# A change to a kernel

A Trainium2 kernel in Tile. Each change is traced through the code before it is run; then its result is given, and at the end why.

## The inputs

From the reference program:

~~~python
D_MODEL = 1024
BATCH = 1
SEQ = 256
DEPTH = 2
N_MIXERS = 4
GROUP_WIDTH = D_MODEL // N_MIXERS
HEAD_DIM = 64
N_HEADS = GROUP_WIDTH // HEAD_DIM
D_FF = ((8 * D_MODEL // 3 + 127) // 128) * 128
CONV_WIDTH = 3
CHUNK = 128
ROPE_BASE = 10000.0
RET_DECAY_EXP0 = 5
RWKV_W_RANK = 32
RWKV_A_RANK = 32
RWKV_G_RANK = 64
RWKV_COLS = 3 * GROUP_WIDTH + 2 * RWKV_W_RANK + 2 * RWKV_A_RANK + RWKV_G_RANK
MLSTM_COLS = 4 * GROUP_WIDTH + 4 * N_HEADS
P_TOTAL = 3 * GROUP_WIDTH + 4 * GROUP_WIDTH + RWKV_COLS + MLSTM_COLS
RMS_EPS = 1e-6
RWKV_GN_EPS = 64e-5
kernel_name = 'hybrid_parallel_mixer_encoder'
_first_inputs = setup_inputs
_narrow_inputs = setup_inputs
~~~

The reference program's inputs, by name, type and shape:

~~~text
x: float32 [1, 256, 1024]
norm_g: float32 [2, 6, 1024]
ffn_w_gate: float32 [2, 2, 1024, 2816]
ffn_w_up: float32 [2, 2, 1024, 2816]
ffn_w_down: float32 [2, 2, 2816, 1024]
w_in: float32 [2, 1024, 3792]
w_out: float32 [2, 1024, 1024]
conv_w: float32 [2, 3, 256]
conv_b: float32 [2, 256]
ret_decay_logit: float32 [2, 2, 4]
rwkv_mu: float32 [2, 960]
rwkv_w0: float32 [2, 2, 256]
rwkv_w2: float32 [2, 2, 32, 256]
rwkv_a0: float32 [2, 2, 256]
rwkv_a2: float32 [2, 2, 32, 256]
rwkv_g2: float32 [2, 64, 256]
rwkv_k_k: float32 [2, 256]
rwkv_k_a: float32 [2, 256]
rwkv_r_k: float32 [2, 4, 64]
rwkv_ln_w: float32 [2, 256]
rwkv_ln_b: float32 [2, 256]
mlstm_i_bias: float32 [2, 2, 4]
mlstm_f_bias: float32 [2, 2, 4]
mlstm_norm_w: float32 [2, 256]
~~~

## The kernel

This version passes the check below. Parts that the changes do not touch are left out, as marked.

~~~python
from contextlib import ExitStack, contextmanager, nullcontext
import numpy as np
import concourse.bass as bass
import concourse.tile as tile
from concourse import mybir
from concourse._compat import with_exitstack
F32 = mybir.dt.float32
F32R = mybir.dt.float32r
BF16 = mybir.dt.bfloat16
AF = mybir.ActivationFunctionType
ALU = mybir.AluOpType
AX = mybir.AxisListType
PSUM = bass.MemoryType.PSUM
P = 128
S = 256
D = 1024
DEPTH = 2
DFF = 2816
NFB = DFF // P
H = 4
HD = 64
L = 64
RMS_EPS = 1e-6
GN_EPS = 64e-5
EMH = 0.6065306597126334
_CSPEC = [
# ... lines 27 to 29 left out
_COFF = {}
# ... lines 31 to 34 left out
NCST = _o
# ... lines 36 to 59 left out
def _rel():
    d = np.arange(384)[None] - np.arange(P)[:, None] - 128
    return np.concatenate([np.maximum(d, 0), np.maximum(-d, 0)], 1).astype(np.float32)
_PSPEC = [
# ... lines 64 to 66 left out
_POFF = {}
# ... lines 68 to 71 left out
NPAR = _o
_Z = {"cb": 0, "cc": 256, "ch": 512, "rq": 768, "rk": 1024, "rv": 1280, "rg": 1536, "zw": 1792,
      "mq": 2752, "mk": 3008, "mv": 3264, "mo": 3520, "mi": 3776, "mf": 3784}
def _rng(a, n):
    return list(range(a, a + n))
def _blocks():
    zw = _Z["zw"]
    wl, al, gl = zw + 768, zw + 832, zw + 896
    b = [_rng(zw + 128 * i, 128) for i in range(6)]
    b.append(_rng(wl, 64) + _rng(al, 32) + _rng(_Z["mi"], 8) + [-1] * 24)
    b.append(_rng(gl, 64) + _rng(al + 32, 32) + _rng(_Z["mf"], 8) + [-1] * 24)
    return b
@with_exitstack
def tile_encoder(ctx: ExitStack, tc: tile.TileContext, x_in, wffn, win, wout, gains, params, idn, cst, rel, out, dbg=None):
    nc = tc.nc
    dbg = dbg or {}
    kp = ctx.enter_context(tc.tile_pool(name="kp", bufs=1))
    rawp = ctx.enter_context(tc.tile_pool(name="rawp", bufs=4))
    wp = ctx.enter_context(tc.tile_pool(name="wp", bufs=8))
    bigp = ctx.enter_context(tc.tile_pool(name="bigp", bufs=1))
    sp = ctx.enter_context(tc.tile_pool(name="sp", bufs=2))
    ps = ctx.enter_context(tc.tile_pool(name="ps", bufs=1, space=PSUM))
    PD, PA, PY = 2, 2, 3
    V, A, G, T = nc.vector, nc.scalar, nc.gpsimd, nc.tensor
    def tt(out, a, b, op, eng=V):
        eng.tensor_tensor(out=out, in0=a, in1=b, op=op)
    def mul(out, a, b, eng=V):
        tt(out, a, b, ALU.mult, eng)
    def add(out, a, b, eng=V):
        tt(out, a, b, ALU.add, eng)
    def sub(out, a, b, eng=V):
        tt(out, a, b, ALU.subtract, eng)
    def ts(out, a, s1, op0, s2=None, op1=None):
        if op1 is None:
            V.tensor_scalar(out=out, in0=a, scalar1=s1, scalar2=None, op0=op0)
        else:
            V.tensor_scalar(out=out, in0=a, scalar1=s1, scalar2=s2, op0=op0, op1=op1)
    def stt(out, a, s, b, op0, op1):
        V.scalar_tensor_tensor(out=out, in0=a, scalar=s, in1=b, op0=op0, op1=op1)
    def act(out, a, f, **kw):
        return A.activation(out, a, f, **kw)
    def red(out, a, op=ALU.add):
        V.tensor_reduce(out=out, in_=a, axis=AX.X, op=op)
    def f(a):
        return a.bitcast(F32)
    def k4(shape, dt=F32, name="k4"):
        return bigp.tile(shape, dt, tag="k4", bufs=13, name=name)
    def m4(shape, dt=F32, name="m4"):
        return bigp.tile(shape, dt, tag="m4", bufs=13, name=name)
    def w4(shape, dt=F32R, name="w4"):
        return wp.tile(shape, dt, tag="w4", name=name)
    def s2(name, shape=(P, 2, S), dt=F32):
        return sp.tile(list(shape), dt, tag="s2", bufs=6, name=name)
    def s1(name, shape=(P, S), dt=F32):
        return sp.tile(list(shape), dt, tag="s1", bufs=4, name=name)
    def a1(name, shape=(P, S), dt=F32):
        return sp.tile(list(shape), dt, tag="a1", bufs=3, name=name)
    def dump(name, ap):
        if name in dbg:
            nc.sync.dma_start(out=dbg[name], in_=ap)
    x = [[kp.tile([P, 512], F32, name=f"x{tk}{h}") for h in range(2)] for tk in range(2)]
    def load_x(tk, h):
        nc.sync.dma_start(out=x[tk][h], in_=x_in[tk * P:(tk + 1) * P, h * 512:(h + 1) * 512])
    ident = kp.tile([P, P], F32, name="ident")
    lg = kp.tile([P, DEPTH, 16], F32, name="lg")
    nhalf = kp.tile([P, 8], F32, name="nhalf")
    G.memset(nhalf, -0.5)
    misc = kp.tile([P, 3], F32, name="misc")
# ... lines 140 to 142 left out
    C = kp.tile([P, NCST], F32, name="C")
    pair = kp.tile([P, 8], F32R, name="pair")
    par, dv = {}, {}
    def c_(n):
        o, w = _COFF[n]
        return C[:, o:o + w]
    SB = [[kp.tile([P, 2, 2, L], F32, name=f"SB{d}{i}") for i in range(2)] for d in range(2)]
# ... lines 150 to 152 left out
    def p_(l, n):
        o, w = _POFF[n]
        return par[l][:, o:o + w]
    def load_small(l):
# ... lines 157 to 167 left out
        t = par[l] = sp.tile([P, NPAR], F32, tag="par", bufs=1, name=f"par{l}")
        nc.sync.dma_start(out=t, in_=params[l])
        t = dv[l] = sp.tile([P, 30], F32, tag="dv", bufs=2, name=f"dv{l}")
# ... lines 171 to 176 left out
    @contextmanager
    def held(*ins):
        with ExitStack() as c:
            for i in ins:
                c.enter_context(tc.issue_after(i.ins))
            yield
    class Stream:
        def __init__(self, dram, name, hold=None, first=False, order=None):
            self.hold, self.first, self.order = hold or {}, first, order
            self.dram, self.name, self.i, self.n = dram, name, 0, dram.shape[1] // 1024
            self.raw = None
        def next(self, pool=None):
            r = rawp.tile([P, 1024], F32, tag="raw", name=f"{self.name}raw{self.i}")
            n = 2 if self.first and self.i < 2 else 1
            for c in range(n):
                o, w = (self.order[self.i] if self.order else self.i) * 1024, 1024 // n
                self.dma = nc.sync.dma_start(out=r[:, c * w:(c + 1) * w], in_=self.dram[:, o + c * w:o + (c + 1) * w])
            if self.first and self.i == 1:
                load_x(1, 0)
                load_x(1, 1)
            new = pool or (w4, w4)
            hi = new[0]([P, 1024], F32R, name=f"{self.name}hi{self.i}")
            lo = new[1]([P, 1024], F32R, name=f"{self.name}lo{self.i}")
            n = 2 if self.i < SPLITC else 1
            with held(*self.hold.get(self.i, ())):
                for c in range(n):
                    cs = slice(c * 1024 // n, (c + 1) * 1024 // n)
                    act(hi[:, cs], r[:, cs], AF.Copy)
                    sub(lo[:, cs], r[:, cs], f(hi[:, cs]))
            self.i += 1
            return hi, lo
    TERMS = ((0, 0), (0, 1), (1, 0))
    def gain(l, i):
        t = k4([P, D], name=f"gain{l}_{i}")
        nc.scalar.dma_start(out=t, in_=gains[l, i:i + 1, :].broadcast_to([P, D]))
        return t
    def rstd(ms, n, name):
        r = sp.tile([P, 8], F32, tag="rstd", bufs=4, name=name)
        tt(r[:, 0:n], ms, nhalf[:, 0:n], ALU.pow, G)
        return r
    def new_xt(l, i):
        new = m4 if i == 2 else k4
        return [new([P, 2, 2, S], F32R, name=f"XT{l}_{i}{q}") for q in range(4)]
    def xt(XT, k, a):
        return XT[k // 2][:, k % 2, a, :]
    def xt2(XT, k):
        return XT[k // 2][:, k % 2, :, :]
    def norm_t(XT, g, tk, tag, hold=()):
        st = sp.tile([P, 3], F32, tag="st", bufs=4, name="st")
        xg = k4([P, D], name="xg")
        for h in range(2):
            hs = slice(h * 512, (h + 1) * 512)
            jk = sp.tile([P, 512], BF16, tag="jk", bufs=1, name="jk")
            with held(*hold):
                act(jk, x[tk][h], AF.Square, scale=1.0 / 32.0, accum_out=st[:, h:h + 1])
            if h == 1:
                stt(st[:, 2:3], st[:, 0:1], RMS_EPS, st[:, 1:2], ALU.add, ALU.add)
                r = rstd(st[:, 2:3], 1, "r_n")
            mul(xg[:, hs], x[tk][h], g[:, hs])
        scaled = V.tensor_scalar(out=xg[:, 0:512], in0=xg[:, 0:512], scalar1=r[:, 0:1], scalar2=None, op0=ALU.mult)
        scaled2 = act(xg[:, 512:1024], xg[:, 512:1024], AF.Copy, scale=r[:, 0:1])
        def turn():
            for q in range(2):
                part(q)
            return (scaled, scaled2), ends
        ends = []
        def part(q):
            pt = ps.tile([P, 4, P], F32, tag=tag, bufs={"d": PD, "a": PA, "y": PY}[tag], name="pt")
            for k in range(4):
                T.transpose(pt[:, k, :], xg[:, (q * 4 + k) * P:(q * 4 + k + 1) * P], ident)
            for j in range(2):
                t = XT[2 * q + j]
                hi, src = t[:, :, 0, tk * P:(tk + 1) * P], pt[:, 2 * j:2 * j + 2, :]
                ends[:] = (act(hi, src, AF.Copy),
                           V.tensor_tensor(out=t[:, :, 1, tk * P:(tk + 1) * P], in0=src, in1=f(hi), op=ALU.subtract))
        return turn
    def norm_first(XT, gT, tk, hold=()):
        st = sp.tile([P, 3], F32, tag="st", bufs=4, name="st")
        xs = k4([P, D], name="xs")
        for h in range(2):
            jk = sp.tile([P, 512], BF16, tag="jk", bufs=1, name="jk")
            with held(*hold):
                act(jk, x[tk][h], AF.Square, scale=1.0 / 32.0, accum_out=st[:, h:h + 1])
        stt(st[:, 2:3], st[:, 0:1], RMS_EPS, st[:, 1:2], ALU.add, ALU.add)
        r = rstd(st[:, 2:3], 1, "r_n")
        scaled = V.tensor_scalar(out=xs[:, 0:512], in0=x[tk][0], scalar1=r[:, 0:1], scalar2=None, op0=ALU.mult)
        act(xs[:, 512:1024], x[tk][1], AF.Copy, scale=r[:, 0:1])
        def turn():
            pts = [ps.tile([P, 4, P], F32, tag="y", bufs=PY, name="pt") for i in range(2)]
            for k in range(8):
                T.transpose(pts[k % 2][:, k // 2, :], xs[:, k * P:(k + 1) * P], ident)
            for k in range(8):
                hi, lo = (xt(XT, k, a)[:, tk * P:(tk + 1) * P] for a in range(2))
                src, gk = pts[k % 2][:, k // 2, :], gT[:, k:k + 1]
                ends[:] = (act(hi, src, AF.Copy, scale=gk),
                           V.scalar_tensor_tensor(out=lo, in0=src, scalar=gk, in1=f(hi), op0=ALU.mult, op1=ALU.subtract))
            return (scaled,), ends
        ends = []
        return turn
    def resid(g, yt, tk, half, store):
        c = 2.0 if half else 1.0
        st = sp.tile([P, 3], F32, tag="st3", bufs=4, name="st3")
        for h in range(2):
            jk = sp.tile([P, 512], BF16, tag="jk", bufs=1, name="jk")
            act(jk, yt[h], AF.Square, scale=c / 32.0, accum_out=st[:, h:h + 1])
        yg = k4([P, D], name="yg")
        mul(yg[:, 0:512], yt[0], g[:, 0:512])
        stt(st[:, 2:3], st[:, 0:1], c * c * RMS_EPS, st[:, 1:2], ALU.add, ALU.add)
        r = rstd(st[:, 2:3], 1, "r_y")
        mul(yg[:, 512:1024], yt[1], g[:, 512:1024])
        for i, c in enumerate((slice(0, 512), slice(512, 768), slice(768, 1024)) if store else (slice(0, 512), slice(512, 1024))):
            xs = x[tk][c.start // 512][:, c.start % 512:c.start % 512 + c.stop - c.start]
            stt(xs, yg[:, c], r[:, 0:1], xs, ALU.mult, ALU.add)
            if store:
                (nc.scalar if i == 1 else nc.sync).dma_start(out=out[tk * P:(tk + 1) * P, c], in_=xs)
    def ytiles(name):
        return [[ps.tile([P, 512], F32, tag="a" if a and b and PY < 4 else "y", bufs=PA if a and b and PY < 4 else PY, name=f"{name}_{a}{b}") for b in range(2)] for a in range(2)]
    def rowgemm(yt, hT, wd, tk, first, last):
        for i, (a, b) in enumerate(TERMS):
            for h in range(2):
                T.matmul(yt[h], lhsT=hT[:, a, tk * P:(tk + 1) * P], rhs=wd[b][:, h * 512:(h + 1) * 512],
                         start=first and i == 0, stop=last and i == 2)
    def colgemm_y(dst, w, XT, hold=None):
        n = 0
        for k in range(8):
            for a, b in TERMS:
                with tc.issue_after(hold.ins) if hold and n == 0 else nullcontext():
                    T.matmul(dst, lhsT=w[a][:, k * P:(k + 1) * P], rhs=xt(XT, k, b), start=n == 0, stop=n == 23)
                n += 1
            if k % KD == KD - 1:
                yield 0.32 * KD
    TA, TB, TC, SG = 4, 2, 5, 2
    NPRO, NEPI, SPLITC, WARM, W_FIN, ZW = 3, 7, 4, 6, 6.0, 2
    RATIO, RATIO2, W_PREP, W_INV, GRAIN, R1, R2, WQ, QG, KD = 0.8, 0.6, 8, 12, 0.8, 1.4, 1.2, 0.12, 8, 2
    def ffn(hold, l, j, XT, before2, ahead, after, first, last, mix_next):
        st = Stream(wffn[l, j], f"f{l}{j}_", hold, first)
        ws, hts, nb = {}, {}, [0]
        def fetch_ab(fb):
            new = (m4, m4) if fb == 2 or (fb == 1 and hold is None) else None
            ws[fb] = [st.next(new), st.next(new)]
        def fetch_d(fb):
            n = fb - (NFB - NEPI)
            new = (k4, m4)
            if n >= 0 and not last:
                if mix_next:
                    new = (m4, m4) if n < 4 else (k4, m4) if n == 4 else (k4, k4)
                else:
                    new = (k4, m4) if n < 3 else (m4, m4)
            ws[fb].append(st.next(new))
        def new_ht(fb):
            if fb >= NFB - 3:
                hts[fb] = sp.tile([P, 2, S], F32R, tag="d2", bufs=3, name="hT")
            else:
                hts[fb] = s2("hT", dt=F32R)
        def half_block(fb, tk, inside=None):
            wa, wb = ws[fb][:2]
            pg = ps.tile([P, 2, P], F32, tag="d", bufs=PD, name="pgh")
# ... lines 334 to 346 left out
        def half_fin(fb, tk, h):
            ph = ps.tile([P, P], F32, tag="o", bufs=1, name="ph")
            T.transpose(ph, h, ident)
            hT = hts[fb]
            act(hT[:, 0, tk * P:(tk + 1) * P], ph, AF.Copy)
            sub(hT[:, 1, tk * P:(tk + 1) * P], ph, f(hT[:, 0, tk * P:(tk + 1) * P]))
        def block(fb, inside=None):
            wa, wb = ws[fb][:2]
            gu = []
            for u in range(2):
                tag = "ddo"[nb[0] % 3]
                nb[0] += 1
                pg = ps.tile([P, 2, S], F32, tag=tag, bufs={"d": PD, "o": 1}[tag], name="pg")
# ... lines 360 to 380 left out
        def rows(fbs, tk):
            for h in range(2):
                for fb in fbs:
                    for i, (a, b) in enumerate(TERMS):
                        ins = T.matmul(y[tk][h], lhsT=hts[fb][:, a, tk * P:(tk + 1) * P], rhs=ws[fb][2][b][:, h * 512:(h + 1) * 512],
                                       start=fb == 0 and i == 0, stop=fb == NFB - 1 and i == 2)
            return ins
        halves = 2 if first else NPRO
        turn = None
        hh = []
        for fb in range(NPRO):
# ... lines 392 to 400 left out
        for fb in range(NPRO):
# ... lines 402 to 429 left out
        for fb in range(fb0, NFB - 4):
# ... lines 431 to 442 left out
        for fb in range(NFB - 3, NFB):
# ... lines 444 to 447 left out
        for fb in range(NFB - 4, NFB - 1):
            rows([fb], 0)
        end0 = rows([NFB - 1], 0)
        turn = after(0, y[0])
        with held(end0):
            for n, fb in enumerate(range(NFB - NEPI, NFB - SG)):
                rows([fb], 1)
                if n == TA and turn:
                    turn()
            rows(range(NFB - SG, NFB), 1)
        return y, {2: done[1:], 3: done[1:]}, mid
    def split_out(dst, src_ps):
        act(dst[:, 0], src_ps, AF.Copy)
        sub(dst[:, 1], src_ps, f(dst[:, 0]))
    def mixers(hold, l, XT, before2, ahead, after):
        st = Stream(win[l], f"i{l}_", hold, order=_rng(0, 14) + _rng(16, 8) + _rng(14, 2) + _rng(24, 6))
        D_ = dv[l]
        PR = lambda n: p_(l, n)
        def vg(before2):
            pv = [ps.tile([P, 512], F32, tag="d", bufs=PD, name=f"pvg{i}") for i in range(2)]
            ws = [st.next() for j in range(4)]
            turn = before2()
            for n in range(16):
                tk, k = divmod(n, 8)
                if n == 8:
                    turn()
                w = ws[k // 2]
                for i, (a, b) in enumerate(TERMS):
                    T.matmul(pv[tk], lhsT=xt(XT, k, a)[:, tk * P:(tk + 1) * P],
                             rhs=w[b][:, (k % 2) * 512:(k % 2 + 1) * 512], start=k == 0 and i == 0, stop=k == 7 and i == 2)
            return pv
        def vg_y():
            pv = [ps.tile([P, 512], F32, tag="d", bufs=PD, name=f"pvh{i}") for i in range(2)]
            pvh.extend(pv)
            for j in range(4):
                w = st.next()
                for tk in range(2):
                    for k in (2 * j, 2 * j + 1):
                        for i, (a, b) in enumerate(TERMS):
                            T.matmul(pv[tk], lhsT=xt(XT, k, a)[:, tk * P:(tk + 1) * P],
                                     rhs=w[b][:, (k % 2) * 512:(k % 2 + 1) * 512], start=k == 0 and i == 0, stop=k == 7 and i == 2)
                        yield 0.64
        pvh = []
        pv = vg(before2)
        v1 = sp.tile([P, 2, H, HD + 1], F32, tag="v1", bufs=1, name="v1")
        G.memset(v1[:, :, :, HD:HD + 1], 1.0)
        og = sp.tile([P, 2, 256], F32, tag="og", bufs=1, name="og")
        for tk in range(2):
# ... lines 496 to 498 left out
        yT = [None] * 4
        def new_yt(m):
            yT[m] = (k4 if m == 2 else m4)([P, 2, 2, S], F32R, name=f"yT{l}_{m}")
        zs2 = [k4([P, 4, S], name=f"zs{i}") for i in range(2)]
        z_last = []
        def zblock(b, w=None):
            for t in zblock_y(b, w):
                pass
        def zblock_y(b, w=None):
            zb = zs2[b // 4][:, b % 4, :]
            pz = ps.tile([P, 512], F32, tag="d", bufs=PD, name="pz")
            yield from colgemm_y(pz[:, 0:S], w or st.next(), XT)
            z_act = act(zb, pz[:, 0:S], AF.Copy, scale=D_[:, b:b + 1])
            for o, i in ((slice(1, S), slice(0, S - 1)), (slice(0, S - 1), slice(1, S))):
                z_stt = V.scalar_tensor_tensor(out=zb[:, o], in0=pz[:, i], scalar=D_[:, 8 + b:9 + b], in1=zb[:, o],
                                               op0=ALU.mult, op1=ALU.add)
            z_last[:] = z_act, z_stt
# ... lines 516 to 519 left out
        def headsum(dst, a):
            for tk in range(2):
                for p in range(2):
                    T.matmul(dst[:, tk, 2 * p:2 * p + 2], lhsT=a[:, p, tk * P:(tk + 1) * P], rhs=c_("bd")[:, 0:65:64],
                             start=tk == 0 and p == 0, stop=True, skip_group_check=True)
        def headspread(dst, r):
            for p in range(2):
                for tk in range(2):
                    for h in range(2):
                        T.matmul(dst[half[h], p, tk * P:(tk + 1) * P], lhsT=r[:, tk, 2 * p + h:2 * p + h + 1].broadcast_to([P, 64]),
                                 rhs=ident, start=p == 0 and tk == 0, stop=True, skip_group_check=True)
# ... lines 531 to 536 left out
        Fw, gT, Mrow, mi, lf = gA[:, 0], gA[:, 1, 0], gB[:, 0:2], gB[:, 2], gB[:, 3]
# ... lines 538 to 546 left out
        def some(n):
            for i in range(n):
                next(z0, None)
        for d in range(2):
            pw = ps.tile([P, 2, S], F32, tag="y", bufs=PY, name="pw")
            pa = ps.tile([P, 2, S], F32, tag="y", bufs=PY, name="pa")
# ... lines 553 to 559 left out
            if d == 0:
                pn = ps.tile([P, 2, 4], F32, tag="y", bufs=PY, name="pn")
                headsum(pn, sq)
                rk = sp.tile([P, 2, 4], F32, tag="rk", bufs=1, name="rk")
                ts(rk, pn, 1048576.0, ALU.mult, 1048576e-24, ALU.max)
                tt(rk, rk, nhalf.rearrange("p (a b) -> p a b", a=2), ALU.pow, G)
            for p in range(2):
                dst = lwt[:, 2 * d + p, :] if d == 0 else lwt[:, 2 * d + p, ::-1]
                act(dst, pw[:, p, :], AF.Tanh, scale=0.5, bias=D_[:, 16 + 2 * d + p:17 + 2 * d + p])
            for p in range(2):
                act(tha[:, 2 * d + p, :], pa[:, p, :], AF.Tanh, scale=0.5, bias=D_[:, 20 + 2 * d + p:21 + 2 * d + p])
        sgl = s1("sgl")
        act(sgl[0:64], zg[0:64, 1, :], AF.Tanh, scale=0.5)
# ... lines 573 to 587 left out
        prk = ps.tile([P, 2, S], F32, tag="y", bufs=PY, name="prk")
# ... lines 589 to 600 left out
        PL = sp.tile([P, 16], F32, tag="PL", bufs=1, name="PL")
        GP = [[None, None], [None, None]]
        gmask = c_("gmask").rearrange("p (o c) -> p o c", o=1).broadcast_to([P, 8, L])
        for d in range(2):
            E4 = E1.rearrange("p (a n) t -> p a n t", a=4)[:, 2 * d:2 * d + 2]
            ar4 = ar[d].rearrange("p (a n) s t -> p a n s t", a=2)
            def tv(a):
                v = a if d == 0 else a[:, ::-1]
                return v.rearrange("p (n t) -> p n t", t=L)
            for p in range(2):
                dp = 2 * d + p
                ee = e2[:, dp, :].rearrange("p (n t) -> p n t", t=L)
                act(kd[:, dp, :], tha[:, dp, :], AF.Identity, scale=D_[:, 24 + p:25 + p], bias=D_[:, 26 + p:27 + p])
                stt(tha[:, dp, :], tha[:, dp, :], 1.0, kk[:, p, :], ALU.add, ALU.mult)
                mul(bk[d][:, p, :, p, :], ee, tv(tha[:, dp, :]))
# ... lines 616 to 620 left out
        V.tensor_copy(out=PL, in_=E1[:, :, L - 1])
        def finish(o_, gate, m, scale=None):
            sq_ = m4([P, 2, S], name="sq_")
            act(sq_, o_, AF.Square, scale=0.125)
            ms = sp.tile([P, 8], F32, tag="ms8", bufs=2, name="ms8")
            red(ms, sq_.rearrange("p a (h v) -> p (a h) v", v=HD))
            ts(ms, ms, RMS_EPS, ALU.add)
            r = rstd(ms, 8, "r8")
            mul(gate, gate, o_)
            g4 = gate.rearrange("p a (h v) -> p (a h) v", v=HD)
            mul(g4, g4, r.rearrange("p (h o) -> p h o", o=1).broadcast_to([P, 8, HD]))
            yield W_FIN
            pt = ps.tile([P, 2, S], F32, tag="a", bufs=PA, name="ptf")
            for c in range(2):
                for tk in range(2):
                    T.transpose(pt[:, c, tk * P:(tk + 1) * P], gate[:, tk, c * P:(c + 1) * P], ident)
            new_yt(m)
            if scale is None:
                split_out(yT[m], pt)
            else:
                for c in range(2):
                    act(yT[m][:, 0, c, :], pt[:, c, :], AF.Copy, scale=scale[:, c:c + 1])
                    stt(yT[m][:, 1, c, :], pt[:, c, :], scale[:, c:c + 1], f(yT[m][:, 0, c, :]), ALU.mult, ALU.subtract)
        hold = {}
        def rwkv():
            yield W_PREP
            for d in range(2):
                for p in range(2):
                    GP[d][p] = k4([P, 8, 2, L], name=f"GP{d}{p}")
                    pgs = [ps.tile([P, 4, P], F32, tag="y", bufs=PY, name=f"pgr{h}") for h in range(2)]
# ... lines 651 to 662 left out
            UV = [k4([P, 2, 4, 2, L], name=f"UV{d}") for d in range(2)]
            bkT = [k4([P, 2, 4, P], name=f"bkT{d}") for d in range(2)]
            akv = k4([P, 2, 4, 2, L], name="akv")
            for d in range(2):
                vv = zv if d == 0 else vr
                pv_ = ps.tile([P, 2, 2, P], F32, tag="y", bufs=PY, name="pv")
# ... lines 669 to 675 left out
                for p in range(2):
                    pk = ps.tile([P, 4, P], F32, tag="y", bufs=PY, name="pk")
# ... lines 678 to 694 left out
            pb = ps.tile([P, 2, S], F32, tag="y", bufs=PY, name="pb")
# ... lines 696 to 699 left out
            pgt = ps.tile([P, 2, S], F32, tag="y", bufs=PY, name="pgt")
# ... lines 701 to 709 left out
            SI = s2("SI", (P, 16, 2, 16))
# ... lines 711 to 719 left out
            SO = s2("SO", (P, 16, 2, 16))
# ... lines 721 to 725 left out
            X = s1("X16", (P, 16, 16))
# ... lines 727 to 740 left out
            G8 = sp.tile([P, 8, 8], F32, tag="G8", bufs=1, name="G8")
            t8 = s2("t8", (P, 8, 8, 8))
            def prod8(dst, a, b):
                mul(t8, a.rearrange("p t (o u) -> p t o u", o=1).broadcast_to([P, 8, 8, 8]),
                    b.rearrange("p u (o j) -> p o j u", o=1).broadcast_to([P, 8, 8, 8]))
                red(dst, t8)
            prod8(G8, A16[:, 8:16, 0:8], Xd[0])
            prod8(X[:, 8:16, 0:8], Xd[1], G8)
            def spread(name, src):
                Xf = s2("Xf", (P, 16, 2, 16))
                mul(Xf, src.rearrange("p t (o u) -> p t o u", o=1).broadcast_to([P, 16, 2, 16]),
                    c_("m01").rearrange("p (o b e) -> p o b e", o=1, e=1).broadcast_to([P, 16, 2, 16]))
                Xs = s2("Xs", (P, 16, 2, 16))
                V.transpose(out=Xs.rearrange("p a b c -> p (a b c)"), in_=Xf.rearrange("p a b c -> p (a b c)"))
                dst = sp.tile([P, 16, 32], F32, tag="d2", bufs=3, name=name)
                A.copy(dst.rearrange("p s (b t) -> p t b s", b=2), Xs)
                return dst
            Dn = spread("Dn", X.rearrange("p a b -> p b a"))
            DT = spread("DT", X)
            def quads():
                for d in range(2):
                    for i in range(8):
                        for q in range(4):
                            yield d, i, q, slice(32 * q, 32 * q + 32), 8 * d + i
            En = sp.tile([P, 16, 32], F32, tag="d2", bufs=3, name="En")
            pe = ps.tile([P, 16, 32], F32, tag="y", bufs=PY, name="pe")
# ... lines 767 to 778 left out
            pf = ps.tile([P, 16, 32], F32, tag="y", bufs=PY, name="pe3")
# ... lines 780 to 784 left out
            pe = ps.tile([P, 16, 32], F32, tag="y", bufs=PY, name="pe2")
# ... lines 786 to 798 left out
            F_ = sp.tile([P, 16, 32], F32, tag="d2", bufs=3, name="F_")
            pe = ps.tile([P, 16, 32], F32, tag="y", bufs=PY, name="pe4")
            pf = ps.tile([P, 16, 32], F32, tag="y", bufs=PY, name="pe5")
# ... lines 802 to 821 left out
            for d in range(2):
                pv_ = ps.tile([P, 4, 2, L], F32, tag="y", bufs=PY, name="pakv")
# ... lines 824 to 831 left out
            oT = ps.tile([P, 2, S], F32, tag="o", bufs=1, name="oT")
            S0 = [None, None]
            for n in range(4):
                for d in range(2):
                    i0 = 8 * d
                    W = akv[:, d, n]
                    if n:
                        pw = ps.tile([P, 2, L], F32, tag="y", bufs=PY, name="pwc")
# ... lines 840 to 843 left out
                        Wn = sp.tile([P, 2, L], F32, tag="W", bufs=2, name="W")
                        add(Wn, pw, W)
                        W = Wn
                    if n < 3:
                        psn = ps.tile([P, 2, 2, L], F32, tag="y", bufs=PY, name="psn")
# ... lines 849 to 854 left out
                    pu = ps.tile([P, 2, L], F32, tag="y", bufs=PY, name="pu")
# ... lines 856 to 889 left out
            pm = ps.tile([P, 2, S], F32, tag="y", bufs=PY, name="pm")
# ... lines 891 to 897 left out
            pv2 = ps.tile([P, 2, 4], F32, tag="y", bufs=PY, name="pv2")
            headsum(pv2, sq2)
            rs = sp.tile([P, 2, 4], F32, tag="rs", bufs=1, name="rs")
# ... lines 901 to 903 left out
            prs = ps.tile([P, 2, S], F32, tag="y", bufs=PY, name="prs")
# ... lines 905 to 912 left out
        cc = sp.tile([P, 2, 8], F32, tag="cc", bufs=1, name="cc")
        em = sp.tile([P, 2, 8], F32, tag="em", bufs=1, name="em")
        rv, rg = rvg[:, 0], rvg[:, 1]
        def scores(t, sk, name):
            pq = [ps.tile([P, 2, S], F32, tag="a", bufs=PA, name=f"{name}{hp}") for hp in range(2)]
            for p in range(2):
                for hp in range(2):
                    T.matmul(pq[hp][:, p, :], lhsT=t[half[hp], 2 + p, sk * P:(sk + 1) * P], rhs=t[half[hp], p, :],
                             start=p == 0, stop=True, skip_group_check=True)
            yield 0.86
            return pq
        def rev_(d):
            return (lambda a: a) if d == 0 else (lambda a: a[:, ::-1])
        def gate_scan(d, after):
            with held(after):
                if d == 0:
                    act(lf[r8], lf[r8], AF.Ln, bias=1.0)
                    stt(lf[r8], xf[r8], 0.0, lf[r8], ALU.min, ALU.subtract)
                rev, Fr, cr = rev_(d), Fw[r8, d, :], gT[32 * d:32 * d + 8, :]
                V.tensor_tensor_scan(out=rev(Fr), data0=ones1[r8].broadcast_to([8, S]), data1=rev(lf[r8]), initial=0.0,
                                     op0=ALU.mult, op1=ALU.add)
                sub(cr, mi[r8], Fr)
                V.tensor_tensor_scan(out=rev(Mrow[r8, d, :]), data0=rev(cr), data1=rev(cr), initial=0.0,
                                     op0=ALU.max, op1=ALU.max)
        def gate_sums():
            MR = s2("MR", dt=F32R)
            G.memset(f(MR[64:128]), 0.0)
            for d in range(2):
                act(MR[r8, d, :], Mrow[r8, d, :], AF.Copy)
            for d in range(2):
                sub(MR[64:72, d, :], Mrow[r8, d, :], f(MR[r8, d, :]))
                add(gT[64 + 32 * d:72 + 32 * d, :], Fw[r8, d, :], Mrow[r8, d, :])
            return MR
        def mq_in(bs):
            for b in bs:
                pz = ps.tile([P, 512], F32, tag="d", bufs=PD, name="pz")
                yield from colgemm_y(pz[:, 0:S], qw[b] if b < 2 else st.next(), XT)
                act(mq[:, b, :], pz[:, 0:S], AF.Copy)
        def z_in():
            for i in range(2):
                yield from zblock_y(4 + i, zw[i])
            hold["zv"] = True
        def ret_in():
            for b in range(4):
                pz = ps.tile([P, 512], F32, tag="d", bufs=PD, name="pz")
                yield from colgemm_y(pz[:, 0:S], st.next(), XT)
                zc = sp.tile([P, S], F32, tag="sh", bufs=2, name="zc")
                for i in range(4):
                    act(zc[32 * i:32 * i + 32], pz[32 * (i ^ 1):32 * (i ^ 1) + 32, 0:S], AF.Copy)
                mul(rq[:, b, :], pz[:, 0:S], c_("cos"))
                mul(zc, zc, c_("sin"))
                add(rq[:, b, :], rq[:, b, :], zc)
        def ret_v():
            yield from vg_y()
            pv = pvh
            for tk in range(2):
                act(rv[:, tk, :], pv[tk][:, 0:256], AF.Copy)
                act(rg[:, tk, :], pv[tk][:, 256:512], AF.Tanh, scale=0.5)
                ts(rg[:, tk, :], rg[:, tk, :], 0.5, ALU.mult, 0.5, ALU.add)
                mul(rg[:, tk, :], rg[:, tk, :], pv[tk][:, 256:512])
        def mlstm():
            while "MR" not in hold:
                yield 0.3
            MR = hold["MR"]
# ... lines 977 to 980 left out
            for d in range(2):
                for hp in range(2):
                    pm_ = ps.tile([P, 2, S], F32, tag="a", bufs=PA, name="pmb")
# ... lines 984 to 988 left out
                    if d == 0 and hp == 0:
                        pc = ps.tile([P, 2, 16], F32, tag="o", bufs=1, name="pc")
# ... lines 991 to 1016 left out
            for tk in range(2):
                for d in range(2):
                    po = ps.tile([P, H, HD + 1], F32, tag="a", bufs=PA, name="pom")
# ... lines 1020 to 1027 left out
                    dn = sp.tile([P, H], F32, tag="dn", bufs=4, name="dn")
# ... lines 1029 to 1032 left out
                    if d == 0:
                        mul(hsum[:, tk], po[:, :, 0:HD], db)
                    else:
                        ob = a1("ob", (P, H, HD))
                        mul(ob, po[:, :, 0:HD], db)
                        add(hsum[:, tk], hsum[:, tk], ob)
            yield from finish(hsum.rearrange("p a h v -> p a (h v)"), og, 3, PR("mn"))
            if l == 0:
                dump("y3", yT[3].bitcast(F32))
        sds = []
        def ret():
            dec = [m4([P, 2, 384], name=f"dec{hp}") for hp in range(2)]
            with held(z_last[1]):
                for h in range(H):
                    dt_ = dec[h % 2][:, h // 2, :]
                    ts(dt_, rl[:, 0, :], lg[:, l, h:h + 1], ALU.mult)
                    stt(dt_, rl[:, 1, :], lg[:, l, 4 + h:5 + h], dt_, ALU.mult, ALU.add)
            for hp in range(2):
                act(dec[hp], dec[hp], AF.Exp)
            sd = [m4([P, H, S], name=f"sd{sk}") for sk in range(2)]
            yield 0.6
            for sk in range(2):
                psr = yield from scores(rq, sk, "psr")
                for hp in range(2):
                    ps_ = psr[hp]
                    sv = sd[sk].rearrange("p (a b) t -> p a b t", b=2)[:, :, hp, :]
                    stt(sv, ps_, 0.125, dec[hp][:, :, P - sk * P:P - sk * P + S], ALU.mult, ALU.mult)
            sds.extend(sd)
        def ret_o():
            sd = sds
            por = ps.tile([P, 2, H, HD], F32, tag="a", bufs=PA, name="por")
            for tk in range(2):
                for h in range(H):
                    for sk in range(2):
                        for c in range(2):
                            T.matmul(por[half[c], tk, h, :], lhsT=sd[sk][:, h, tk * P + 64 * c:tk * P + 64 * c + 64],
                                     rhs=rv[:, sk, h * HD:(h + 1) * HD],
                                     start=(tk == 0 and h == 0 and sk == 0), stop=sk == 1, skip_group_check=True)
                    yield 0.34
            yield from finish(por.rearrange("p a h v -> p a (h v)"), rg, 1)
            if l == 0:
                dump("y1", yT[1].bitcast(F32))
        def conv():
            cwp = PR("cw")
            new_yt(0)
            for b in range(2):
                zc = []
                for n in ("cb", "cc"):
                    pz = ps.tile([P, 512], F32, tag="d", bufs=PD, name="pz")
                    yield from colgemm_y(pz[:, 0:S], st.next(), XT, hold["q"])
                    t = a1(n)
                    act(t, pz[:, 0:S], AF.Copy)
                    zc.append(t)
                pz = ps.tile([P, 512], F32, tag="d", bufs=PD, name="pz")
                yield from colgemm_y(pz[:, 0:S], st.next(), XT, hold["q"])
                up = sp.tile([P, S + 2], F32, tag="zp", bufs=2, name="up")
                G.memset(up[:, 0:1], 0.0)
                G.memset(up[:, S + 1:S + 2], 0.0)
                mul(up[:, 1:S + 1], pz[:, 0:S], zc[1])
                yc = sp.tile([P, S], F32, tag="sh", bufs=2, name="yc")
                ts(yc, up[:, 1:S + 1], cwp[:, 3 * b + 1:3 * b + 2], ALU.mult, PR("cb")[:, b:b + 1], ALU.add)
                stt(yc, up[:, 0:S], cwp[:, 3 * b:3 * b + 1], yc, ALU.mult, ALU.add)
                stt(yc, up[:, 2:S + 2], cwp[:, 3 * b + 2:3 * b + 3], yc, ALU.mult, ALU.add)
                mul(yc, yc, zc[0])
                split_out(yT[0][:, :, b, :], yc)
            if l == 0:
                dump("y0", yT[0].bitcast(F32))
        def mix(a, b, ratio):
            ta = tb = 0.0
            for w in a:
                going = False
                ta += w
                yield w
                while ratio * ta - tb >= GRAIN or (going and tb < ratio * ta):
                    going = True
                    t = next(b, None)
                    if t is None:
                        tb = 1e9
                    else:
                        tb += t
                        yield t
            yield from b
        def seq_(*gs):
            for g in gs:
                yield from g
        def until(last, g):
            for w in g:
                yield w
                if w == last:
                    return
        ro = ret_o()
        fill1 = seq_(mq_in((0, 1)), z_in(), ret_in(), mix(ret(), ret_v(), R1), mix(until(W_FIN, ro), mq_in((2, 3)), R1))
        so = Stream(wout[l], f"o{l}_", order=[2, 3, 4, 5, 0, 1, 6, 7])
        y = [[ps.tile([P, 512], F32, tag=t, bufs=b, name=f"ym{l}_{a}{h}") for h in range(2)]
             for a, (t, b) in enumerate((("d", PD), ("a", PA)))]
        wo = []
        def project():
            for i in range(6):
                wo.append(so.next((w4, w4) if i < 2 else (m4, m4)))
                rowgemm(y[0], yT[(1, 0, 3)[i // 2]][:, :, i % 2, :], wo[i], 0, i == 0, False)
                yield 0.64
            wo.extend([so.next((m4, m4)), so.next((w4, w4))])
        fill2 = seq_(mix(seq_((1.0 for i in range(1)), ro, mlstm()), conv(), R2), project())
        tm = tf = 0.0
        rest, ratio = fill1, RATIO
        for w in rwkv():
            if w == "gains":
                for step in range(3):
                    ahead(step)
                continue
            if w == "zv":
                while "zv" not in hold:
                    tf += next(rest)
                continue
# ... lines 1147 to 1152 left out
            if ratio * tm - tf >= GRAIN:
                while tf < ratio * tm:
                    t = next(rest, None)
                    tf = 1e9 if t is None else tf + t
        for t in rest:
            pass
        def wo_rows(i, tk, h):
            for n, (a, b) in enumerate(TERMS):
                T.matmul(y[tk][h], lhsT=yT[(1, 0, 3, 2)[i // 2]][:, a, i % 2, tk * P:(tk + 1) * P],
                         rhs=wo[i][b][:, h * 512:(h + 1) * 512], start=tk == 1 and i == 0 and n == 0, stop=i == 7 and n == 2)
        for tk, i in ((0, 6), (1, 0), (1, 1), (1, 2), (0, 7)):
            for h in range(2):
                wo_rows(i, tk, h)
        turn = after(0, y[0])
        for h in range(2):
            wo_rows(3, 1, h)
        for h in range(2):
            for i in range(4, 8):
                wo_rows(i, 1, h)
                if h == 0 and i == TC:
                    turn()
# ... lines 1174 to 1178 left out
    XT = new_xt(0, 0)
    g8, gT = s1("g8", (8, P)), sp.tile([P, 8], F32, tag="rstd", bufs=4, name="gT")
# ... lines 1181 to 1185 left out
    pq = ps.tile([P, 256], F32, tag="o", bufs=1, name="pq")
    z = SB[0][0].rearrange("p a b c -> p (a b c)")
    for i in range(WARM):
        T.matmul(pq, lhsT=z[:, 0:P], rhs=z, start=True, stop=True)
        if i == WARM - 2:
            pgT = ps.tile([P, 8], F32, tag="a", bufs=PA, name="pgT")
            T.transpose(pgT, g8, ident[0:8, 0:8])
            act(gT, pgT, AF.Copy)
    done = norm_first(XT, gT, 0)()
    pend = lambda: norm_first(XT0, gT, 1, done[1])
    XT0, done = XT, {0: done[0], 1: done[1]}
    for n, (kind, l, j) in enumerate(seq):
        i = gi[(kind, j)]
        half = kind == "f"
        nxt = seq[n + 1] if n + 1 < len(seq) else None
        box = {}
        def ahead(step, l=l, i=i, nxt=nxt, box=box):
            if step == 0:
                box["g"] = gain(l, i + 1)
            elif step == 1 and nxt:
                box["gn"] = gain(nxt[1], gi[(nxt[0], nxt[2])])
            elif nxt:
                box["XT"] = new_xt(nxt[1], gi[(nxt[0], nxt[2])])
        def after(tk, yt, half=half, nxt=nxt, box=box):
            resid(box["g"], yt, tk, half, nxt is None)
            if nxt:
                return norm_t(box["XT"], box["gn"], tk, "a" if tk else "d" if half else "y")
        if kind == "f":
            y, done, mid = ffn(done, l, j, XT, pend, ahead, after, n == 0, nxt is None, nxt is not None and nxt[0] == "m")
        else:
            y, done = mixers(done, l, XT, pend, ahead, after)
        if kind == "f" and j == 0:
            with held(*mid):
                load_small(l)
        if nxt:
            pend = lambda after=after, y=y: after(1, y[1])
            XT = box["XT"]
        else:
# ... lines 1224 to 1234 left out
    def colb(ix):
        return wz[:, :, ix].reshape(DEPTH, 8, P, P).transpose(0, 2, 1, 3).reshape(DEPTH, P, 1024)
    def rowb(c0):
        return w[:, :, c0:c0 + 512].reshape(DEPTH, 8, P, 512).transpose(0, 2, 1, 3).reshape(DEPTH, P, 4096)
# ... lines 1239 to 1243 left out
    win = np.ascontiguousarray(np.concatenate(pcs, -1))
    wo = f("w_out").reshape(DEPTH, 8, P, D)[:, [6, 7, 2, 3, 0, 1, 4, 5]]
    wout = np.ascontiguousarray(wo.transpose(0, 2, 1, 3)).reshape(DEPTH, P, 8 * D)
    par = np.zeros((DEPTH, P, NPAR), np.float32)
    def put(n, a, r0=0):
        o, wd = _POFF[n]
        par[:, r0:r0 + a.shape[1], o:o + wd] = a
    def chan(a):
        return np.moveaxis(a.reshape(DEPTH, -1, P), 1, 2)
# ... lines 1253 to 1275 left out
_ORDER = ["x", "wffn", "win", "wout", "gains", "params", "idn", "cst", "rel"]
def kernel(**inputs):
# ... lines 1278 to 1282 left out
    for name in _ORDER:
        a = np.ascontiguousarray(lay[name])
        arrays[f"in_{name}_dram"] = a
        args.append(nc.dram_tensor(f"in_{name}_dram", a.shape, mybir.dt.from_np(a.dtype), kind="ExternalInput").ap())
    o = nc.dram_tensor("out_0_dram", (S, D), F32, kind="ExternalOutput").ap()
# ... lines 1288 to 1292 left out
~~~

## The check

Each version is built for the chip and then run in the instruction-level simulator with its race detector on. The run must end, and the outputs must be finite and agree with the reference within bounds. A version can fail by a data race, a semaphore race, a deadlock, NaN or inf, wrong values, a read of memory that it has not written, or a refusal by the build. The simulator fills memory that was never written with NaN and refuses most reads of bytes that still belong to an earlier tile. Tile gives a tile its slot at its first write; tiles of one tag take their slots in the order in which the code first writes them, while other ready work may be reordered; a deadlock over slots is found when the kernel is built. The race detector takes semaphore waits and drains, with what follows from them, as order. Queue order serves between TensorE's matmuls and transposes, except in the row-tile case below; on another engine it does not order a compute instruction's write after an earlier compute instruction's read, whatever the distance. It also counts as data races, when nothing orders them, two engines on one PSUM bank and 32-partition quadrant, reads included; two matmuls from different row tiles of one tiling mode into one bank and quadrant; and two Pool instructions in which different Q7 cores both read or both write the same 16 partitions, the cores being counted from each operand's start partition. A wait on an engine's compute instruction covers its earlier compute instructions. Most reads of SBUF or PSUM bytes last written under another tensor's name are refused, padding included.

## Change 1, to the kernel above

~~~diff
--- before.py
+++ after.py
@@ -198,11 +198,12 @@
             hi = new[0]([P, 1024], F32R, name=f"{self.name}hi{self.i}")
             lo = new[1]([P, 1024], F32R, name=f"{self.name}lo{self.i}")
             n = 2 if self.i < SPLITC else 1
+            self.halves = []
             with held(*self.hold.get(self.i, ())):
                 for c in range(n):
                     cs = slice(c * 1024 // n, (c + 1) * 1024 // n)
-                    act(hi[:, cs], r[:, cs], AF.Copy)
-                    sub(lo[:, cs], r[:, cs], f(hi[:, cs]))
+                    self.halves.append((act(hi[:, cs], r[:, cs], AF.Copy),
+                                        V.tensor_tensor(out=lo[:, cs], in0=r[:, cs], in1=f(hi[:, cs]), op=ALU.subtract)))
             self.i += 1
             return hi, lo
     TERMS = ((0, 0), (0, 1), (1, 0))
@@ -261,17 +262,20 @@
         r = rstd(st[:, 2:3], 1, "r_n")
         scaled = V.tensor_scalar(out=xs[:, 0:512], in0=x[tk][0], scalar1=r[:, 0:1], scalar2=None, op0=ALU.mult)
         act(xs[:, 512:1024], x[tk][1], AF.Copy, scale=r[:, 0:1])
-        def turn():
+        def turn(halfway=None):
             pts = [ps.tile([P, 4, P], F32, tag="y", bufs=PY, name="pt") for i in range(2)]
             for k in range(8):
                 T.transpose(pts[k % 2][:, k // 2, :], xs[:, k * P:(k + 1) * P], ident)
             for k in range(8):
                 hi, lo = (xt(XT, k, a)[:, tk * P:(tk + 1) * P] for a in range(2))
                 src, gk = pts[k % 2][:, k // 2, :], gT[:, k:k + 1]
-                ends[:] = (act(hi, src, AF.Copy, scale=gk),
+                with held(*(halfway(tuple(ends)) if halfway and k == 4 else ())):
+                    e_ = act(hi, src, AF.Copy, scale=gk)
+                ends[:] = (e_,
                            V.scalar_tensor_tensor(out=lo, in0=src, scalar=gk, in1=f(hi), op0=ALU.mult, op1=ALU.subtract))
-            return (scaled,), ends
+            return ()
         ends = []
+        turn.ends, turn.scaled = ends, scaled
         return turn
     def resid(g, yt, tk, half, store):
         c = 2.0 if half else 1.0
@@ -305,15 +309,25 @@
                 n += 1
             if k % KD == KD - 1:
                 yield 0.32 * KD
-    TA, TB, TC, SG = 4, 2, 5, 2
+    TA, TB, TC, SG = 4, 2, 7, 2
     NPRO, NEPI, SPLITC, WARM, W_FIN, ZW = 3, 7, 4, 6, 6.0, 2
     RATIO, RATIO2, W_PREP, W_INV, GRAIN, R1, R2, WQ, QG, KD = 0.8, 0.6, 8, 12, 0.8, 1.4, 1.2, 0.12, 8, 2
-    def ffn(hold, l, j, XT, before2, ahead, after, first, last, mix_next):
+    def ffn(hold, l, j, XT, before1, before2, ahead, after, first, last, mix_next):
         st = Stream(wffn[l, j], f"f{l}{j}_", hold, first)
         ws, hts, nb = {}, {}, [0]
         def fetch_ab(fb):
-            new = (m4, m4) if fb == 2 or (fb == 1 and hold is None) else None
-            ws[fb] = [st.next(new), st.next(new)]
+            m = (m4, m4)
+            new = m if fb == 2 or (fb == 1 and hold is None) else None
+            ws[fb] = [st.next(new)]
+            def second(ends=None):
+                if ends:
+                    st.hold[1] = ends
+                ws[fb].append(st.next(new))
+                return st.halves[0]
+            if before1 and fb == 0:
+                before1(second)
+            else:
+                second()
         def fetch_d(fb):
             n = fb - (NFB - NEPI)
             new = (k4, m4)
@@ -455,12 +469,12 @@
                 if n == TA and turn:
                     turn()
             rows(range(NFB - SG, NFB), 1)
-        return y, {2: done[1:], 3: done[1:]}, mid
+        return y, {i: done[1:] for i in range(2 if mix_next else 1, 4)}, mid
     def split_out(dst, src_ps):
         act(dst[:, 0], src_ps, AF.Copy)
         sub(dst[:, 1], src_ps, f(dst[:, 0]))
     def mixers(hold, l, XT, before2, ahead, after):
-        st = Stream(win[l], f"i{l}_", hold, order=_rng(0, 14) + _rng(16, 8) + _rng(14, 2) + _rng(24, 6))
+        st = Stream(win[l], f"i{l}_", hold, order=_rng(0, 14) + _rng(16, 4) + _rng(14, 2) + _rng(20, 10))
         D_ = dv[l]
         PR = lambda n: p_(l, n)
         def vg(before2):
@@ -557,7 +571,7 @@
                 T.matmul(pa[:, p, :], lhsT=aw[64:96, p * P:(p + 1) * P], rhs=zg[64:96, d, :],
                          start=p == 0, stop=True, skip_group_check=True)
             some(2 * ZW)
-            if d == 0:
+            if d == 1:
                 pn = ps.tile([P, 2, 4], F32, tag="y", bufs=PY, name="pn")
                 headsum(pn, sq)
                 rk = sp.tile([P, 2, 4], F32, tag="rk", bufs=1, name="rk")
@@ -619,7 +633,7 @@
                 mul(kd[:, dp, :], kd[:, dp, :], zk[:, p, :])
                 mul(bk[d][:, p, :, 1 - p, :], ee, tv(kd[:, dp, :]))
         V.tensor_copy(out=PL, in_=E1[:, :, L - 1])
-        def finish(o_, gate, m, scale=None):
+        def finish(o_, gate, m, scale=None, tag="a"):
             sq_ = m4([P, 2, S], name="sq_")
             act(sq_, o_, AF.Square, scale=0.125)
             ms = sp.tile([P, 8], F32, tag="ms8", bufs=2, name="ms8")
@@ -630,7 +644,7 @@
             g4 = gate.rearrange("p a (h v) -> p (a h) v", v=HD)
             mul(g4, g4, r.rearrange("p (h o) -> p h o", o=1).broadcast_to([P, 8, HD]))
             yield W_FIN
-            pt = ps.tile([P, 2, S], F32, tag="a", bufs=PA, name="ptf")
+            pt = ps.tile([P, 2, S], F32, tag=tag, bufs={"a": PA, "o": 1}[tag], name="ptf")
             for c in range(2):
                 for tk in range(2):
                     T.transpose(pt[:, c, tk * P:(tk + 1) * P], gate[:, tk, c * P:(c + 1) * P], ident)
@@ -1036,7 +1050,7 @@
                         ob = a1("ob", (P, H, HD))
                         mul(ob, po[:, :, 0:HD], db)
                         add(hsum[:, tk], hsum[:, tk], ob)
-            yield from finish(hsum.rearrange("p a h v -> p a (h v)"), og, 3, PR("mn"))
+            yield from finish(hsum.rearrange("p a h v -> p a (h v)"), og, 3, PR("mn"), "o")
             if l == 0:
                 dump("y3", yT[3].bitcast(F32))
         sds = []
@@ -1121,7 +1135,29 @@
                 if w == last:
                     return
         ro = ret_o()
-        fill1 = seq_(mq_in((0, 1)), z_in(), ret_in(), mix(ret(), ret_v(), R1), mix(until(W_FIN, ro), mq_in((2, 3)), R1))
+        fill1 = seq_(mq_in((0, 1)), z_in(), ret_in(), mq_in((2, 3)), mix(ret(), ret_v(), R1), until(W_FIN, ro))
+        so = Stream(wout[l], f"o{l}_", order=[2, 3, 4, 5, 0, 1, 6, 7])
+        y = [[ps.tile([P, 512], F32, tag=t, bufs=b, name=f"ym{l}_{a}{h}") for h in range(2)]
+             for a, (t, b) in enumerate((("d", PD), ("a", PA)))]
+        wo = []
+        def wo_rows(i, tk, h):
+            for n, (a, b) in enumerate(TERMS):
+                T.matmul(y[tk][h], lhsT=yT[(1, 0, 3, 2)[i // 2]][:, a, i % 2, tk * P:(tk + 1) * P],
+                         rhs=wo[i][b][:, h * 512:(h + 1) * 512], start=i == 0 and n == 0, stop=i == 7 and n == 2)
+        def project():
+            for i in range(8):
+                wo.append(so.next((w4, w4) if i < 2 or i == 7 else (m4, m4)))
+            for i, tk in ((0, 0), (1, 0), (2, 0), (3, 0), (0, 1), (1, 1), (4, 0), (5, 0)):
+                for h in range(2):
+                    wo_rows(i, tk, h)
+                yield 0.64
+        def until(last, g):
+            for w in g:
+                yield w
+                if w == last:
+                    return
+        ro = ret_o()
+        fill1 = seq_(mq_in((0, 1)), z_in(), ret_in(), mq_in((2, 3)), mix(ret(), ret_v(), R1), until(W_FIN, ro))
         so = Stream(wout[l], f"o{l}_", order=[2, 3, 4, 5, 0, 1, 6, 7])
         y = [[ps.tile([P, 512], F32, tag=t, bufs=b, name=f"ym{l}_{a}{h}") for h in range(2)]
              for a, (t, b) in enumerate((("d", PD), ("a", PA)))]
@@ -1156,21 +1192,19 @@
                     tf = 1e9 if t is None else tf + t
         for t in rest:
             pass
-        def wo_rows(i, tk, h):
-            for n, (a, b) in enumerate(TERMS):
-                T.matmul(y[tk][h], lhsT=yT[(1, 0, 3, 2)[i // 2]][:, a, i % 2, tk * P:(tk + 1) * P],
-                         rhs=wo[i][b][:, h * 512:(h + 1) * 512], start=tk == 1 and i == 0 and n == 0, stop=i == 7 and n == 2)
-        for tk, i in ((0, 6), (1, 0), (1, 1), (1, 2), (0, 7)):
+        for tk, i in ((0, 6), (1, 2), (0, 7)):
             for h in range(2):
                 wo_rows(i, tk, h)
         turn = after(0, y[0])
         for h in range(2):
             wo_rows(3, 1, h)
+        for i in (4, 5):
+            for h in range(2):
+                wo_rows(i, 1, h)
+        turn()
         for h in range(2):
-            for i in range(4, 8):
+            for i in (6, 7):
                 wo_rows(i, 1, h)
-                if h == 0 and i == TC:
-                    turn()
         return y, None
     seq = []
     for l in range(DEPTH):
@@ -1191,9 +1225,9 @@
             pgT = ps.tile([P, 8], F32, tag="a", bufs=PA, name="pgT")
             T.transpose(pgT, g8, ident[0:8, 0:8])
             act(gT, pgT, AF.Copy)
-    done = norm_first(XT, gT, 0)()
-    pend = lambda: norm_first(XT0, gT, 1, done[1])
-    XT0, done = XT, {0: done[0], 1: done[1]}
+    turn0 = norm_first(XT, gT, 0)
+    pend = lambda: norm_first(XT0, gT, 1, turn0.ends)
+    XT0, done = XT, {0: (turn0.scaled,)}
     for n, (kind, l, j) in enumerate(seq):
         i = gi[(kind, j)]
         half = kind == "f"
@@ -1211,7 +1245,7 @@
             if nxt:
                 return norm_t(box["XT"], box["gn"], tk, "a" if tk else "d" if half else "y")
         if kind == "f":
-            y, done, mid = ffn(done, l, j, XT, pend, ahead, after, n == 0, nxt is None, nxt is not None and nxt[0] == "m")
+            y, done, mid = ffn(done, l, j, XT, turn0 if n == 0 else None, pend, ahead, after, n == 0, nxt is None, nxt is not None and nxt[0] == "m")
         else:
             y, done = mixers(done, l, XT, pend, ahead, after)
         if kind == "f" and j == 0:
~~~

### Trace

1. The diff, hunk by hunk.
 - `Stream.next`: keeps the `act` and `tensor_tensor` handles in `self.halves`; same operands.
 - `norm_first.turn`: takes `halfway`, called at `k == 4`; returns `()`; exposes `ends` and `scaled`.
 - Constants: `TC` 5 to 7. `ffn` gains `before1`; `fetch_ab` splits the second fetch into `second`.
 - `ffn` return: hold keys 1..3, or 2..3 when `mix_next`.
 - `mixers` stream order: 0-13, 16-19, 14-15, 20-29.
 - `pn`/`rk` move from `d == 0` to `d == 1` (tag "y").
 - `finish` gets a PSUM tag; mLSTM's uses "o".
 - A block is inserted: `ro`, `fill1`, `so`, `y`, `wo`, `wo_rows`, a new `project`, `until`, then `ro`, `fill1`, `so`, `y` again, followed by the untouched context.
 - The tail of `mixers`: old `wo_rows` removed, calls reordered.
 - Driver: `turn0`, `pend`, `done`, and the call of `ffn`.

2. `self.halves`. The sub is now spelled `V.tensor_tensor(out=lo, in0=r, in1=f(hi), op=ALU.subtract)`, which is what `sub` expands to. Engine, memory and operands are unchanged. Closed.

3. Can the first `ffn` form a cycle through `halfway`? `turn0` is created before the loop; `fetch_ab(0)` fetches stream entry 0, then calls `before1(second)`. At k = 0..3, `ends` holds the k = 3 pair when k = 4 begins. `halfway(tuple(ends))` sets `st.hold[1]`; `hold` is the non-empty dict `{0: (turn0.scaled,)}`, so `hold or {}` is that same dict. `second` then traces entry 1 behind the k = 3 pair, and returns `st.halves[0]`, behind which the k = 4 `act` goes. The edges run from k = 3 to entry 1, first half, to k = 4. Every edge points forward in the code.
 - `pts` take two of three "y" slots, and the eight transposes do not need entry 1.
 - `pend` reads `turn0.ends`, a list filled when `turn0` runs. It is passed as `hold` and expanded later, if `before2` is called after `fetch_ab(0)`; the calls are in lines left out.
 - `turn` now returns `()`; the use of `before2`'s result in `ffn` is also left out, so that remains unknown. The printed `vg` ignores it.

4. Does the stream order still match its consumers? Entries 0-13 go to `vg` (4), eight z blocks and two of `qw`. Then `ret_in` takes four (16-19), `mq_in((2, 3))` two (14, 15), `ret_v` four (20-23), and conv six (24-29). Under the old order, `ret_in` took 16-19, `ret_v` 20-23, `mq_in` 14-15 and conv 24-29. Each consumer gets the same entries. Closed by `fill1 = seq_(mq_in((0, 1)), z_in(), ret_in(), mq_in((2, 3)), mix(ret(), ret_v(), R1), until(W_FIN, ro))`.

5. `pn` at `d == 1`. `sq` was already read at `d == 0`, so it is written earlier. Outside the moved lines, `rk` is not read in the loop as far as the printed code shows. Tag "y" takes pw, pa, pn in turn with three slots, and each is drained by Tanh or `ts`. Closed.

6. Tag "o" for mLSTM's `ptf`: bufs is 1, shape [P, 2, 256] fp32, one bank. Its order follows `pc`, and `oT` of `rwkv` shares the slot. A cycle would need the drain of `oT` to depend on something behind `ptf`; parts of `rwkv` and `mlstm` are left out. No printed line closes such a cycle. A consequence for tag "a": mLSTM no longer ends on it with `ptf`; its last tiles there are the four `po`.

7. Which definitions survive in the inserted block? Python binds the last. `ro`, `fill1`, `so` and `y` are rebound before anything runs; the first generators are never advanced, and the first `y` tiles are never written, so they take no slot. After the second `y` the context lines remain: `wo = []`, then the old `def project()`:
 `rowgemm(y[0], yT[(1, 0, 3)[i // 2]][:, :, i % 2, :], wo[i], 0, i == 0, False)` for i in 0..5, then `wo.extend([so.next((m4, m4)), so.next((w4, w4))])`.
 No hunk deletes that definition. It comes after the new `project`, so `fill2 = seq_(..., project())` runs the old one. The new one, which holds the `(0, 1), (1, 1)` pairs, is dead code.

8. What does the live `project` write? Only `y[0]`: i = 0 with `start=True` on the first term, then up to i = 5. `wo` has eight entries afterwards with the same pools as before, so indices 6 and 7 exist.

9. The tail by hand. `for tk, i in ((0, 6), (1, 2), (0, 7))` gives `wo_rows(6, 0, h)`, `wo_rows(2, 1, h)`, `wo_rows(7, 0, h)`. Then come `wo_rows(3, 1, h)`, i = 4 and 5 for tk 1, `turn()`, and i = 6 and 7 for tk 1.
 - For `y[0]`: i = 0..5 from `project`, then 6 and 7. Complete.
 - For `y[1]`: i = 2, 3, 4, 5, 6, 7. Entries 0 and 1, which multiply `yT[1]` (the retention mixer), never occur. The removed loop had `(1, 0), (1, 1)`; their intended replacement is in the dead `project`.

10. Start flag on `y[1]`. The live `wo_rows` has `start=i == 0 and n == 0`. The first matmul into each of `y[1][0]` and `y[1][1]` is i = 2, n = 0, so `start=False`; no matmul into `y[1]` ever has `start=True`. The Trainium skill's PSUM page states that a matmul without `first_mm` adds where the written bit is set and overwrites where it is clear, and that bits persist until a `first_mm` covers that bank and quadrant.

11. Which bits and bytes are there? `y[1]` takes both "a" slots (PA = 2). The preceding "a" tiles in code order are the mLSTM `po` tiles [P, 4, 65], four of them over tk and d, so both slots last held one. `ret_o` comes before mLSTM in `seq_(..., ro, mlstm())`, and mLSTM's `finish` now uses "o". The matmuls of `po` write up to 260 columns on all partitions (`hsum` reads `po[:, :, 0:HD]`), which sets bits there. Nothing clears them before `y[1]`, since vector and scalar writes do not touch bits. So the i = 2 matmul over 512 columns adds onto bytes that `po` wrote. That accumulation is a read of another tile's bytes, which the check refuses.

12. If that accumulation were not treated as a read, tokens 128-255 would still lack the retention contribution and carry mLSTM sums, so `resid` would give wrong values. These matmuls also lack `skip_group_check`, so a group check might object to a group without a start; no printed line shows where such a check acts.

13. Ranking. The live old `project` and the missing `(0, 1)`, `(1, 1)` pairs are certain on every schedule, for both layers. The first thing met is the unstarted accumulation into `y[1]` over bytes of `po`. Forecast: refused as a read of another tile's data, with wrong values as the next likely form, and a refusal by a group check or a slot cycle through left-out lines less likely.

Verdict before the run: it reads memory that it has not written, or goes out of bounds (chance of passing: 2 in 100).

### Result

The version read memory that it had not written, or went out of bounds.

~~~text
RuntimeError: Attempt to read data for psum tensor ym0_10_2451 (id: 79) accessed memory that's potentially conflicting with
  - pom_3893 (line 1033, id: 158)
~~~

## Trying a fix

Steps 7 and 9 to 11 found this fault: `ym0_10` (id 79) is `y[1][0]` of layer 0, accumulated without a start over `pom_3893` (id 158, to which line 1033 belongs). The repair removes the repeated block together with the old `project`.

~~~diff
--- before.py
+++ after.py
@@ -1152,21 +1152,4 @@
                     wo_rows(i, tk, h)
                 yield 0.64
-        def until(last, g):
-            for w in g:
-                yield w
-                if w == last:
-                    return
-        ro = ret_o()
-        fill1 = seq_(mq_in((0, 1)), z_in(), ret_in(), mq_in((2, 3)), mix(ret(), ret_v(), R1), until(W_FIN, ro))
-        so = Stream(wout[l], f"o{l}_", order=[2, 3, 4, 5, 0, 1, 6, 7])
-        y = [[ps.tile([P, 512], F32, tag=t, bufs=b, name=f"ym{l}_{a}{h}") for h in range(2)]
-             for a, (t, b) in enumerate((("d", PD), ("a", PA)))]
-        wo = []
-        def project():
-            for i in range(6):
-                wo.append(so.next((w4, w4) if i < 2 else (m4, m4)))
-                rowgemm(y[0], yT[(1, 0, 3)[i // 2]][:, :, i % 2, :], wo[i], 0, i == 0, False)
-                yield 0.64
-            wo.extend([so.next((m4, m4)), so.next((w4, w4))])
         fill2 = seq_(mix(seq_((1.0 for i in range(1)), ro, mlstm()), conv(), R2), project())
         tm = tf = 0.0
~~~

The live `project` now issues `wo_rows(0, 1, h)` first into `y[1]`, with a start, and each half of `y` receives entries 0 to 7 once. The main new risk is that all eight `wo` pairs are fetched before the first matmul: ten `m4` tiles beside `yT[0]`, `yT[1]` and `yT[3]` fill exactly 13 slots. The old order reached the same total, so a slot cycle through left-out `rwkv` lines is possible but unlikely. Chance of passing: 88 in 100.

The patched version passed the check.

The pass confirms that one live `project` with `wo_rows(0, 1, h)` first cures the fault, without added ordering; the patched version was not run on a chip. The feared slot cycle did not show. Given up is the old `project`'s fetching of `wo` pairs 0 to 5 just before their `y[0]` products, which the change itself replaces. The tail needed no edit. The other hunks passed together, and none is proven alone.

## Why change 1 failed

The deciding rule comes from the check and the PSUM rule that step 10 cites: a matmul without a start adds wherever the written bit is set, so an accumulation whose first matmul lacks one can add onto bytes of the slot's earlier tile. Before the change, `start=tk == 1 and i == 0 and n == 0` together with `(1, 0)` ahead of `(1, 1)` and `(1, 2)` protected `y[1]`.

A chip would be harmed (not run): the `yT[1]` products for tokens 128 to 255 are missing whatever the bits hold.

The trace in hindsight. The forecast was right. Steps 7, 9 and 10 decided it, and step 11 named `po` as the previous holder, which the message confirms. The result settles steps 10 and 12: the accumulation was treated as a read and refused, and no group check came first. The build also got past step 6's possible slot cycle, and did so again in the patched version. Steps 3 and 6 partly rested on left-out lines, as did step 11's account of the bits that `po` sets. The second fault, the missing retention products, is gone from the patched version.

To carry over. When a change moves an accumulation's first matmul into a new function, check that no later definition of the same name replaces it, and that the first matmul issued into each bank and quadrant of a PSUM tile still has start True.
